# Dense SwiGLU gate and up products rewritten as 512-column float32r matmuls over an interleaved high/low activation tensor, with two PSUM banks per product and new evacuation steps

A Trainium2 kernel in raw Bass, reviewed for correctness before it was run.

## The reference

~~~python
import math
import jax, jax.numpy as jnp
from jax import lax
import numpy as np
D_MODEL = 1024
BATCH = 1
SEQ = 256
DEPTH = 2
CHUNK = 64
N_A = DEPTH // 2
N_B = DEPTH - N_A
N_DENSE = (DEPTH + 1) // 2
N_MOE = DEPTH // 2
CONV_WIDTH = 31
HEAD_DIM = 64
N_HEADS = D_MODEL // HEAD_DIM
N_KV_HEADS = 4
GROUP = N_HEADS // N_KV_HEADS
WINDOW_CHUNKS = 2
NUM_BUCKETS = 32
MAX_DISTANCE = 128
D_FF = 2816
N_EXPERTS = 8
TOP_K = 2
D_FF_EXPERT = 3584
EPS = 1e-6
kernel_name = "yoco_conformer_swa_sink_moe"
def rmsnorm(x, g):
    xf = x.astype(jnp.float32)
    y = xf * lax.rsqrt(jnp.mean(xf * xf, axis=-1, keepdims=True) + EPS) * g.astype(jnp.float32)
    return y.astype(x.dtype)
def layernorm(x, g, b):
    xf = x.astype(jnp.float32)
    mu = jnp.mean(xf, axis=-1, keepdims=True)
    var = jnp.mean(jnp.square(xf - mu), axis=-1, keepdims=True)
    y = (xf - mu) * lax.rsqrt(var + EPS) * g.astype(jnp.float32) + b.astype(jnp.float32)
    return y.astype(x.dtype)
def swiglu(t, w_gate, w_up, w_down):
    return (jax.nn.silu(t @ w_gate) * (t @ w_up)) @ w_down
def conformer_conv_module(h, pw1_w, pw1_b, dw_w, dw_b, ln_g, ln_b, pw2_w, pw2_b):
    u = h @ pw1_w + pw1_b
    a, gate = jnp.split(u, 2, axis=-1)
    u = a * jax.nn.sigmoid(gate)
    u = lax.conv_general_dilated(
        u, dw_w[:, None, :].astype(u.dtype),
        window_strides=(1,), padding=[(CONV_WIDTH - 1, 0)],
        dimension_numbers=("NWC", "WIO", "NWC"),
        feature_group_count=D_MODEL) + dw_b
    u = jax.nn.silu(layernorm(u, ln_g, ln_b))
    return u @ pw2_w + pw2_b
def t5_bucket(rel):
    nb = NUM_BUCKETS // 2
    ret = jnp.where(rel > 0, nb, 0)
    n = jnp.abs(rel)
    max_exact = nb // 2
    nf = jnp.maximum(n, 1).astype(jnp.float32)
    large = max_exact + (jnp.log(nf / max_exact) / math.log(MAX_DISTANCE / max_exact)
                         * (nb - max_exact)).astype(jnp.int32)
    large = jnp.minimum(large, nb - 1)
    return ret + jnp.where(n < max_exact, n, large)
def band(t):
    prev = jnp.pad(t, ((0, 0), (1, 0), (0, 0), (0, 0), (0, 0)))[:, :-1]
    return jnp.concatenate([prev, t], axis=2)
def sliding_window_sink_attention(h, k_band, v_band, w_q, sinks, w_o, rel_bias):
    B, S, _ = h.shape
    nc = S // CHUNK
    q = (h @ w_q).reshape(B, nc, CHUNK, N_KV_HEADS, GROUP, HEAD_DIM)
    scores = jnp.einsum("bcqkgd,bcjkd->bckgqj", q, k_band).astype(jnp.float32)
    scores = scores * (HEAD_DIM ** -0.5)
    qi = jnp.arange(CHUNK)[:, None]
    kj = jnp.arange(WINDOW_CHUNKS * CHUNK)[None, :]
    buckets = t5_bucket(kj - CHUNK - qi)
    bias = rel_bias.astype(jnp.float32)[buckets]
    bias = jnp.transpose(bias, (2, 0, 1)).reshape(N_KV_HEADS, GROUP, CHUNK, WINDOW_CHUNKS * CHUNK)
    valid = (jnp.arange(nc)[:, None] > 0) | (kj >= CHUNK)
    valid = valid[None, :, None, None, None, :]
    scores = jnp.where(valid, scores + bias, -1e30)
    s = sinks.astype(jnp.float32).reshape(N_KV_HEADS, GROUP)[None, None, :, :, None, None]
    m = jnp.maximum(jnp.max(scores, axis=-1, keepdims=True), s)
    p = jnp.exp(scores - m)
    probs = p / (jnp.sum(p, axis=-1, keepdims=True) + jnp.exp(s - m))
    out = jnp.einsum("bckgqj,bcjkd->bcqkgd", probs.astype(v_band.dtype), v_band)
    return out.reshape(B, S, N_HEADS * HEAD_DIM) @ w_o
def moe_swiglu(h, router_w, router_b, w_gate, w_up, w_down):
    B, S, D = h.shape
    t = h.reshape(B * S, D)
    logits = (t @ router_w).astype(jnp.float32) + router_b.astype(jnp.float32)
    top_v, top_i = lax.top_k(logits, TOP_K)
    gates = jax.nn.softmax(top_v, axis=-1)
    combine = jnp.sum(jax.nn.one_hot(top_i, N_EXPERTS, dtype=jnp.float32) * gates[..., None], axis=1)
    combine = combine.astype(t.dtype)
    out = jnp.zeros_like(t)
    for e in range(N_EXPERTS):
        out = out + combine[:, e:e + 1] * swiglu(t, w_gate[e], w_up[e], w_down[e])
    return out.reshape(B, S, D)
def setup_inputs(seed: int = 0) -> dict:
    key = jax.random.key(seed)
    ks = jax.random.split(key, 32)
    f32 = jnp.float32
    def nrm(k, shape, fan_in):
        return jax.random.normal(k, shape, f32) * (fan_in ** -0.5)
    def gain(k, shape):
        return jnp.ones(shape, f32) + 0.01 * jax.random.normal(k, shape, f32)
    def small(k, shape, scale=0.01):
        return scale * jax.random.normal(k, shape, f32)
    D = D_MODEL
    return {
        "x": jax.random.normal(ks[0], (BATCH, SEQ, D), f32),
        "norm_mix_g": gain(ks[1], (DEPTH, D)),
        "norm_ffn_g": gain(ks[2], (DEPTH, D)),
        "conv_pw1_w": nrm(ks[3], (N_A, D, 2 * D), D),
        "conv_pw1_b": small(ks[4], (N_A, 2 * D)),
        "conv_dw_w": nrm(ks[5], (N_A, CONV_WIDTH, D), CONV_WIDTH),
        "conv_dw_b": small(ks[6], (N_A, D)),
        "conv_ln_g": gain(ks[7], (N_A, D)),
        "conv_ln_b": small(ks[8], (N_A, D)),
        "conv_pw2_w": nrm(ks[9], (N_A, D, D), D),
        "conv_pw2_b": small(ks[10], (N_A, D)),
        "kv_norm_g": gain(ks[11], (D,)),
        "w_k": nrm(ks[12], (D, N_KV_HEADS * HEAD_DIM), D),
        "w_v": nrm(ks[13], (D, N_KV_HEADS * HEAD_DIM), D),
        "w_q": nrm(ks[14], (N_B, D, N_HEADS * HEAD_DIM), D),
        "attn_sinks": small(ks[15], (N_B, N_HEADS), 0.5),
        "w_o": nrm(ks[16], (N_B, N_HEADS * HEAD_DIM, D), N_HEADS * HEAD_DIM),
        "rel_bias": small(ks[17], (NUM_BUCKETS, N_HEADS), 0.5),
        "ffd_w_gate": nrm(ks[18], (N_DENSE, D, D_FF), D),
        "ffd_w_up": nrm(ks[19], (N_DENSE, D, D_FF), D),
        "ffd_w_down": nrm(ks[20], (N_DENSE, D_FF, D), D_FF),
        "moe_router_w": nrm(ks[21], (N_MOE, D, N_EXPERTS), D),
        "moe_router_b": small(ks[22], (N_MOE, N_EXPERTS)),
        "moe_w_gate": nrm(ks[23], (N_MOE, N_EXPERTS, D, D_FF_EXPERT), D),
        "moe_w_up": nrm(ks[24], (N_MOE, N_EXPERTS, D, D_FF_EXPERT), D),
        "moe_w_down": nrm(ks[25], (N_MOE, N_EXPERTS, D_FF_EXPERT, D), D_FF_EXPERT),
        "final_norm_g": gain(ks[26], (D,)),
    }
def reference(x, norm_mix_g, norm_ffn_g, conv_pw1_w, conv_pw1_b, conv_dw_w, conv_dw_b,
              conv_ln_g, conv_ln_b, conv_pw2_w, conv_pw2_b, kv_norm_g, w_k, w_v, w_q,
              attn_sinks, w_o, rel_bias, ffd_w_gate, ffd_w_up, ffd_w_down, moe_router_w,
              moe_router_b, moe_w_gate, moe_w_up, moe_w_down, final_norm_g):
    B, S, _ = x.shape
    nc = S // CHUNK
    k_band = None
    v_band = None
    for l in range(DEPTH):
        h = rmsnorm(x, norm_mix_g[l])
        if l < N_A:
            x = x + conformer_conv_module(h, conv_pw1_w[l], conv_pw1_b[l], conv_dw_w[l], conv_dw_b[l],
                                          conv_ln_g[l], conv_ln_b[l], conv_pw2_w[l], conv_pw2_b[l])
        else:
            if l == N_A:
                kv_in = rmsnorm(x, kv_norm_g)
                k_band = band((kv_in @ w_k).reshape(B, nc, CHUNK, N_KV_HEADS, HEAD_DIM))
                v_band = band((kv_in @ w_v).reshape(B, nc, CHUNK, N_KV_HEADS, HEAD_DIM))
            j = l - N_A
            x = x + sliding_window_sink_attention(h, k_band, v_band, w_q[j], attn_sinks[j], w_o[j], rel_bias)
        h = rmsnorm(x, norm_ffn_g[l])
        i = l // 2
        if l % 2 == 0:
            x = x + swiglu(h, ffd_w_gate[i], ffd_w_up[i], ffd_w_down[i])
        else:
            x = x + moe_swiglu(h, moe_router_w[i], moe_router_b[i], moe_w_gate[i], moe_w_up[i], moe_w_down[i])
    return rmsnorm(x, final_norm_g)
_drawn_inputs = setup_inputs
def setup_inputs(seed=0):
    import zlib
    import numpy as np
    out = dict(_drawn_inputs(seed))
    spreads = {}
    factors = {'kv_norm_g': 8.0,
     'attn_sinks': 64.0,
     'final_norm_g': 31.468,
     'conv_ln_b': 2.895,
     'moe_router_b': 8.0}
    for name, (base, spread) in spreads.items():
        noise = np.random.default_rng([zlib.crc32(name.encode()), seed]).standard_normal(out[name].shape)
        drawn = base * np.exp(spread * noise) if base else spread * noise
        out[name] = __import__('jax').numpy.asarray(drawn.astype(out[name].dtype))
    for name, factor in factors.items():
        out[name] = (out[name] * factor).astype(out[name].dtype)
    return out
~~~

## The kernel before

This version passed the check below.

Parts that the change does not touch are left out, as marked.

~~~python
import math
from contextlib import ExitStack
import numpy as np
import concourse.bass as bass
from concourse import mybir
P = 128
S = 256
D = 1024
TT = S // P
DC = D // P
HALF = 512
CONV = 31
CHUNK = 64
HEADS, KV_HEADS, HD = 16, 4, 64
GROUP = HEADS // KV_HEADS
BAND = 2 * CHUNK
BUCKETS = 32
DELTAS = CHUNK + BAND
F_DENSE, F_BLOCK = 2816, 256
FB = F_DENSE // F_BLOCK
E, F_EXP = 8, 3584
EB = F_EXP // HALF
EPS = 1e-6
UNIT = 2048
RING = 7
HUNIT = UNIT // 2
SPLITS = 4
# ... lines 28 to 30 left out
U_FFD = U_PW2 + PW2_UNITS
U_KV = U_FFD + FFD_UNITS
U_Q = U_KV + KV_UNITS
U_O = U_Q + Q_UNITS
U_MOE = U_O + O_UNITS
PASS_UNITS = 6 * EB
PASS_HALVES = 2 * PASS_UNITS
MAX_PASSES = 11
DVE_CHUNKS = 5
PE_CHUNKS = DC - DVE_CHUNKS
DIAGS = 16
SHARED_TAPS = 12
# ... lines 43 to 48 left out
ALU = mybir.AluOpType
ACT = mybir.ActivationFunctionType
AX = mybir.AxisListType
# ... lines 52 to 68 left out
    return order + [(c, w) for c in range(DVE_CHUNKS + 1, DC) for w in range(CONV)]
def vector_taps():
    order = [(c, w) for w in range(CONV) for c in (0, 1)]
    for i in range(CONV):
        order += [(2, i), (3, i)]
        if 7 <= i < 7 + SHARED_TAPS:
            order.append((4, i - 7))
    return order + [(c, w) for w in range(SHARED_TAPS, CONV) for c in (4, DVE_CHUNKS)]
def trunk(nc, x, norm_mix_g, norm_ffn_g, conv_pw1_w, conv_pw1_b, conv_dw_w, conv_dw_b, conv_ln_g,
          conv_ln_b, conv_pw2_w, conv_pw2_b, kv_norm_g, w_k, w_v, w_q, attn_sinks, w_o, rel_bias,
          ffd_w_gate, ffd_w_up, ffd_w_down, moe_router_w, moe_router_b, moe_w_gate, moe_w_up,
          moe_w_down, final_norm_g, bucket_onehot, out):
    ctx = ExitStack()
    with ctx:
        def sb(name, shape, dt=F32):
            return ctx.enter_context(nc.sbuf_tensor(name, shape, dt))
        def sem(name):
            return ctx.enter_context(nc.semaphore(name))
        ring = sb("ring", [P, RING, UNIT])
        wh = sb("wh", [P, SPLITS, HUNIT], F32R)
        wl = sb("wl", [P, SPLITS, HUNIT], F32R)
        high = sb("high", [P, CHUNK + DC * S], F32R)
        low = sb("low", [P, CHUNK + DC * S], F32R)
        ath = sb("ath", [P, 4, P], F32R)
        atl = sb("atl", [P, 4, P], F32R)
        hnl = sb("hnl", [P, TT, D], F32R)
        yh = sb("yh", [P, D], F32R)
        yl = sb("yl", [P, D], F32R)
        pick = sb("pick", [P, TT, P], F32R)
        placeT = sb("placeT", [P, S], F32R)
        gate_slot = sb("gate_slot", [P, 1])
        xg_rows = sb("xg_rows", [P, D])
        qh = sb("qh", [P, DC, S], F32R)
        ql = sb("ql", [P, DC, S], F32R)
        prob = sb("prob", [P, 2, TT, GROUP, BAND])
        bias = sb("bias", [P, 2, TT, GROUP, BAND])
        gB = sb("gB", [P, D])
        rw = sb("rw", [P, DC, E])
        nsinks = sb("nsinks", [P, HEADS])
        X = sb("X", [P, TT, D])
        R1 = sb("R1", [P, 2048])
        R2 = sb("R2", [P, DC * (S + CONV - 1)])
        R3 = sb("R3", [P, 3136])
        ident = sb("ident", [P, P])
        ones = sb("ones", [P, P])
        cv = sb("cv", [P, CV_ROWS])
        sinks = sb("sinks", [P, HEADS])
        rb = sb("rb", [P, E])
        ss = sb("ss", [P, 5, TT])
        ms = sb("ms", [P, 5, TT])
        rstd = sb("rstd", [P, 5, TT])
        mhalf = sb("mhalf", [P, TT])
        eps = sb("eps", [P, 1])
        warm = sb("warm", [P, 2])
        small = sb("small", [P, 236])
        tab = sb("tab", [P, 64], I32)
        PB = [ctx.enter_context(nc.psum_tensor(f"bank{b}", [P, HALF], F32)) for b in range(8)]
        scratch = nc.dram_tensor("bias_scratch", [HEADS, CHUNK, DELTAS], F32).ap()
        hT = R1[:, :].rearrange("p (k s) -> p k s", k=DC)
        hTh, hTl = (part[:, CHUNK:].rearrange("p (k s) -> p k s", k=DC) for part in (high, low))
        upad = R2[:, :].rearrange("p (k s) -> p k s", k=DC)
        sq = R2[:, 0:2048].rearrange("p (k s) -> p k s", k=DC)
        dw = R3[:, 2816:3072].rearrange("p (k w) -> p k w", k=DC)
        rows = R3[:, 0:1024]
        pw2_bias = R3[:, 0:1024]
        cvrows = R3[0:CV_ROWS, 1024:1152]
        sig = R3[:, 1024:1536].rearrange("p (b s) -> p b s", b=2)
        vA = R3[:, 1536:1536 + DVE_CHUNKS * S].rearrange("p (k s) -> p k s", k=DVE_CHUNKS)
        vB = R1[:, 0:PE_CHUNKS * S].rearrange("p (k s) -> p k s", k=PE_CHUNKS)
        taps = prob[:, :, :, :, :].rearrange("p b t h k -> p (b t h) k")
        ln_std = R1[:, 1024:1280]
        ln_rstd = R1[:, 1280:1536]
        diag = R3[:, 2560:2816].rearrange("p (t c) -> p t c", t=TT)
        onehot = R3[0:BUCKETS, 1152:1152 + DELTAS]
        relb = R3[0:BUCKETS, 1344:1344 + HEADS]
        bias_rows = small[0:HEADS, 0:DELTAS]
        facth = ath[:, :, :].rearrange("p (c t) s -> p c (t s)", c=2)
        factl = atl[:, :, :].rearrange("p (c t) s -> p c (t s)", c=2)
        def fact_parts(i):
            return (qh[:, 0:2, :], ql[:, 0:2, :]) if i == FB - 1 else (facth, factl)
        fsil = R3[:, 0:1024].rearrange("p (b c) -> p b c", b=2)
        fact = R3[:, 1024:2048].rearrange("p (b j s) -> p b j s", b=2, j=2)
        QT = R2[:, 0:2048].rearrange("p (k s) -> p k s", k=DC)
        KT = R3[:, 0:CHUNK + KV_HEADS * S]
        KTg = KT[:, CHUNK:].rearrange("p (j a s) -> p j a s", j=2, a=2)
        VB = R3[:, 1088:2112].rearrange("p (c d) -> p c d", c=4)
        probT = R1[:, :].rearrange("p (b t h q) -> p b t h q", b=2, t=TT, h=GROUP)
        softm = small[:, 0:192].rearrange("p (g v t h) -> p g v t h", g=KV_HEADS, v=6, t=TT)
        xgh = low[:, CHUNK:CHUNK + D].rearrange("p (k s) -> p k s", k=DC)
        xgl = low[:, CHUNK + D:CHUNK + 2 * D].rearrange("p (k s) -> p k s", k=DC)
        hn = prob[:, :, :, :, :].rearrange("p b t h k -> p b (t h k)")
        hnh = high[:, CHUNK:CHUNK + TT * D].rearrange("p (t d) -> p t d", t=TT)
        hrT = R2[:, 0:2048].rearrange("p (k s) -> p k s", k=DC)
        act = R3[:, 0:512]
        pickg = R3[:, 1280:1536].rearrange("p (t s) -> p t s", t=TT)
        iota = R3[:, 2816:3072]
        tri = R3[:, 2368:2496]
        iota_i = R3[:, 2112:2368].bitcast(I32)
        gF = R2[:, 0:1024]
        def col(a, n=TT * E):
            return small[:, a:a + n]
        def by_tile(a):
            return col(a).rearrange("p (t e) -> p t e", t=TT)
        logit, best, first, second = by_tile(0), by_tile(16), by_tile(32), by_tile(48)
        bestf, mask, rankm, comb = by_tile(64), by_tile(80), by_tile(96), by_tile(112)
        gap, gexp, g1, g2 = col(128, 2), col(130, 2), col(132, 2), col(134, 2)
        over, cum, wide, extra = col(136, 8), col(144, 8), col(152, 8), col(160, 4)
        tabf = col(200, 36)
        best_i = tab[:, 40:56].bitcast(U32).rearrange("p (t e) -> p t e", t=TT)
        slot_in = [sem(f"slot_in{i}") for i in range(RING)]
        units_used = sem("units_used")
        x_in = [sem(f"x_in{t}") for t in range(TT)]
        params_in = sem("params_in")
# ... lines 182 to 203 left out
        diag_ready = sem("diag_ready")
        xT_done = sem("xT_done")
        hT_act = sem("hT_act")
        hT_dve = sem("hT_dve")
        sig_ready = sem("sig_ready")
        glu_ready = sem("glu_ready")
        tap_act = sem("tap_act")
        tap_used = sem("tap_used")
        dwT = sem("dwT")
        v_ready = sem("v_ready")
        mean_done = sem("mean_done")
        vc_ready = sem("vc_ready")
        sq_ready = sem("sq_ready")
        var_done = sem("var_done")
        std_ready = sem("std_ready")
        vn_ready = sem("vn_ready")
        s_ready = sem("s_ready")
        tile_done = sem("tile_done")
        x_upd = sem("x_upd")
        dve = sem("dve_chain")
        fsil_ready = sem("fsil_ready")
        fact_ready = sem("fact_ready")
        k_evicted = sem("k_evicted")
        v_evicted = sem("v_evicted")
        kv_pads = sem("kv_pads")
        router_in = sem("router_in")
        scores_done = sem("scores_done")
        biased = sem("biased")
        nmax_ready = sem("nmax_ready")
        exp_done = sem("exp_done")
        rden_ready = sem("rden_ready")
        prob_ready = sem("prob_ready")
        pT_done = sem("pT_done")
        pT_act = sem("pT_act")
        pv_done = sem("pv_done")
        o_ready = sem("o_ready")
        hn_ready = sem("hn_ready")
        hnh_ready = sem("hnh_ready")
        hnl_ready = sem("hnl_ready")
        hrT_done = sem("hrT_done")
        hrT_act = sem("hrT_act")
        hrT_dve = sem("hrT_dve")
        logits_done = sem("logits_done")
# ... lines 247 to 290 left out
        def half_no(n, h):
            return 2 * (n - U_FFD) + h
        def product_done(eng, n, later=0):
            if n < U_FFD:
                eng.wait_ge(units_used, n + 1)
            else:
                eng.wait_ge(halves_used, later * PASS_HALVES + half_no(n, 1) + 1)
        dense_at = {u: U_FFD + n for n, u in enumerate(dense_units())}
        expert_at = {u: U_MOE + n for n, u in enumerate(expert_units())}
        def ring_half(n, h):
            return slot(n)[:, h * HUNIT:(h + 1) * HUNIT]
        def place(n, h):
            return half_no(n, h) % SPLITS
        def split_done(eng, n, h, later=0):
            eng.wait_ge(wl_ready, later * PASS_HALVES + half_no(n, h) + 1)
        def v_chunk(c):
# ... lines 307 to 317 left out
        A_X, B_X, C_X = 4, 8, 12
        NORM_X = [0, A_X, B_X, C_X, None]
# ... lines 320 to 394 left out
        def _(pool):
# ... lines 396 to 428 left out
            pool.affine_select(out=tri, in_=tri, compare_op=ALU.is_gt, fill=0.0, base=0,
                               pattern=[[1, P]], channel_multiplier=-1).then_inc(consts, 1)
            pool.memset(KT[:, 0:CHUNK], 0.0).then_inc(kv_pads, 1)
            pool.memset(VB[0:64, 0, :], 0.0).then_inc(kv_pads, 1)
            pool.wait_ge(bias_out, 16)
# ... lines 434 to 439 left out
            def cut_bias(g):
                pool.wait_ge(bias_in[g], 64)
                pool.memset(bias[0:64, g % 2, 0, :, 0:CHUNK], -1e30).then_inc(bias_cut, 1)
            load_bias(0)
            load_bias(1)
# ... lines 445 to 463 left out
        def _(sa):
# ... lines 465 to 521 left out
            for t in range(TT):
                for part, (lo, hi) in enumerate(((0, DVE_CHUNKS), (DVE_CHUNKS, DC))):
                    sa.wait_ge(vc_ready, 2 * t + part + 1)
                    sa.activation(tokens(sq[:, lo:hi, :], t), tokens(vA if part == 0 else vB, t),
                                  ACT.Square).then_inc(sq_ready, 1)
            for t in range(TT):
                sa.wait_ge(var_done, t + 1)
                sa.activation(ln_std[:, t * P:(t + 1) * P], PB[3 - t][:, 0:P], ACT.Sqrt,
                              bias=eps[:, 0:1]).then_inc(std_ready, 1)
            sa.activation(warm[:, 1:2], eps[:, 0:1], ACT.Silu).then_inc(tables, 1)
            for t in range(TT):
                for c in range(DC):
                    sa.wait_ge(vn_ready, 2 * t + (1 if c < DVE_CHUNKS else 2))
                    sa.activation(tokens(sq[:, c, :], t), tokens(v_chunk(c), t), ACT.Silu,
                                  bias=cv[:, CV_LNB + c:CV_LNB + c + 1],
                                  scale=cv[:, CV_LNG + c:CV_LNG + c + 1]).then_inc(s_ready, 1)
            def high_parts(n, later=0):
                for h in range(2):
                    if n >= U_MOE or half_no(n, h) >= SPLITS:
                        sa.wait_ge(halves_used, later * PASS_HALVES + (half_no(n, h) - SPLITS + 1))
                    if h == 0:
                        landed(sa, n, later)
                    sa.copy(wh[:, place(n, h), :], ring_half(n, h)).then_inc(wh_ready, 1)
            def norm_high(n, dst, gain):
                for k in range(DC):
                    sa.wait_ge(xT_done, 4 * n + k // 2 + 1)
                    sa.mul(dst[:, k, :], xT_bank(k), cv[:, gain + k:gain + k + 1]).then_inc(h_high, 1)
            def fact_high(i):
                if 0 < i < FB - 1:
                    product_done(sa, dense_at["d", i - 1])
                sa.wait_ge(fact_ready, i + 1)
                sa.copy(fact_parts(i)[0], fact[:, i % 2]).then_inc(facth_ready, 1)
            high_parts(dense_at["g", 0])
            high_parts(dense_at["u", 0])
            norm_squares(1, R1)
            norm_high(1, hTh, CV_FFN0)
            for i in range(FB):
                product_done(sa, dense_at["g", i])
                if i >= 2:
                    sa.wait_ge(fact_ready, i - 1)
                sa.activation(fsil[:, i % 2, :], PB[4][:, :], ACT.Silu).then_inc(fsil_ready, 1)
                if i:
                    high_parts(dense_at["d", i - 1])
                if i + 1 < FB:
                    high_parts(dense_at["g", i + 1])
                fact_high(i)
                if i + 1 < FB:
                    high_parts(dense_at["u", i + 1])
            high_parts(dense_at["d", FB - 1])
            high_parts(U_KV)
            norm_squares(2, R1)
            norm_high(2, hTh, CV_KV)
            high_parts(U_KV + 1)
            for k in range(DC):
                if k % 2 == 0:
                    sa.wait_ge(h_low, DC + k + 2)
                sa.mul(qh[:, k, :], xT_bank(k), cv[:, CV_MIX1 + k:CV_MIX1 + k + 1]).then_inc(q_high, 1)
            high_parts(U_Q)
            product_done(sa, U_KV)
            for a in range(2):
                sa.copy(KTg[64 * a:64 * a + 64, :, 1, :],
                        PB[0][64:128, :].rearrange("p (j s) -> p j s", j=2)).then_inc(k_evicted, 1)
            sa.wait_ge(v_evicted, 3)
            sa.copy(VB[:, 1:4:2, :], PB[1][:, :].rearrange("p (c d) -> p c d", c=2)).then_inc(v_evicted, 1)
            high_parts(U_Q + 1)
            def queries(g):
# ... lines 588 to 597 left out
            def probs_T(g):
                for t in range(TT):
                    sa.wait_ge(pT_done, TT * g + t + 1)
                    sa.copy(probT[:, g % 2, t], PB[own_bank(g) + t][:, :]).then_inc(pT_act, 1)
            queries(0)
            high_parts(U_Q + 2)
# ... lines 604 to 624 left out
            def token_high(t):
                sa.wait_ge(hn_ready, t + 1)
                sa.wait_ge(rstd_ready, 3 * TT + t + 1)
                sa.mul(hnh[:, t, :], hn[:, t, :], rstd[:, 3, t:t + 1]).then_inc(hnh_ready, 1)
            norm_square(3, 0, R1)
            router_in_T(0)
# ... lines 631 to 637 left out
            def take_rows(i):
                for half in range(2):
                    sa.wait_ge(rows_done, 2 * i + half + 1)
                    sa.copy(xg_rows[:, half * HALF:(half + 1) * HALF], PB[5 + half][:, :]).then_inc(rows_ready, 1)
            def take_xg(i):
                for q in range(2):
                    sa.wait_ge(gathered, 2 * i + q + 1)
                    sa.copy(xgh[:, 4 * q:4 * q + 4, :], PB[5 + q][:, :].rearrange("p (k s) -> p k s", k=4))\
                        .then_inc(xgh_ready, 1)
            def split_high(i, kind, b):
                for part in range(2):
                    high_parts(expert_at[kind, b, part], i)
            def silu(i, b):
                product_done(sa, expert_at["g", b, 1], i)
                sa.activation(act, PB[0][:, :], ACT.Silu).then_inc(sil_ready, 1)
            def act_high(i, b):
                sa.wait_ge(actT_done, i * EB + (b + 1))
                sa.copy(ath[:, :, :], PB[2][:, :].rearrange("p (j s) -> p j s", j=4)).then_inc(ath_ready, 1)
            def expert_pass(i, last):
                split_high(i, "u", 0)
# ... lines 658 to 663 left out
                sa.wait_ge(place_done, i + 1)
                sa.copy(placeT[:, :], PB[7][:, 0:S]).then_inc(place_ready, 1)
                sa.copy(gate_slot[:, :], PB[7][:, S:S + 1]).then_inc(place_ready, 1)
                for b in range(2, EB):
                    split_high(i, "g", b)
# ... lines 669 to 698 left out
        def _(pe):
            used = [0]
            def consume(ins):
                used[0] += 1
                ins.then_inc(units_used, 1)
            def keep_busy(bank, n):
                for _ in range(n):
                    pe.matmul(PB[bank][:, 0:P], ident[:, :], ident[:, :], start=True, stop=True)
# ... lines 707 to 718 left out
            def h_ready(n, k):
                pe.wait_ge(hT_dve if k // 2 % 2 else hT_act, 4 * n + k // 4 * 2 + k % 2 + 1)
            norm_T(0)
            pe.wait_ge(taps_in, 32)
# ... lines 723 to 766 left out
            for t in range(TT):
                for c in range(DC):
                    pe.wait_ge(sq_ready, 2 * t + (1 if c < DVE_CHUNKS else 2))
                    mm = pe.matmul(PB[3 - t][:, 0:P], ones[:, :], tokens(sq[:, c, :], t), start=(c == 0),
                                   stop=(c == DC - 1))
# ... lines 772 to 788 left out
            def three_passes(out_bank, a, b, start, stop, **kw):
                for n, (lhs, rhs) in enumerate(((a[0], b[0]), (a[1], b[0]), (a[0], b[1]))):
                    mm = pe.matmul(out_bank, lhs, rhs, start=start and n == 0, stop=stop and n == 2, **kw)
                return mm
            def parts(n, h, cols):
                return wh[:, place(n, h), cols], wl[:, place(n, h), cols]
            def column_product(n, banks, act_parts, ready):
                for h in range(2):
                    split_done(pe, n, h)
                    for q in range(4):
                        k = 4 * h + q
                        ready(k)
                        for c in range(2):
                            mm = three_passes(banks(c), parts(n, h, slice(q * S + c * P, q * S + (c + 1) * P)),
                                              (act_parts[0][:, k, :], act_parts[1][:, k, :]),
                                              k == 0 and c == 0, k == DC - 1, skip_group_check=True)
                    mm.then_inc(halves_used, 1)
            def row_product(n, banks, act_parts, first, last):
                order = [(h, t) for h in range(2) for t in range(TT)]
                if last:
                    order = [(h, t) for t in range(TT) for h in range(2)]
                for h, t in order:
                    if t == 0:
                        split_done(pe, n, h)
                    for half in range(2):
                        mm = three_passes(banks(t, half)[:, :],
                                          [a[:, h, t * P:(t + 1) * P] for a in act_parts],
                                          parts(n, h, slice(half * HALF, (half + 1) * HALF)),
                                          first and h == 0, last and h == 1)
                    if t == 1:
                        mm.then_inc(halves_used, 1)
                    elif last and h == 1:
                        mm.then_inc(tile_done, 1)
            norm_T(1)
            def dense_in(i):
                for kind, bank, free in (("g", 4, fsil_ready), ("u", 5, fact_ready)):
                    if i:
                        pe.wait_ge(free, i)
                    elif kind == "g":
                        pe.wait_ge(h_low, 2)
                    def ready(k):
                        if i == 0 and kind == "g":
                            pe.wait_ge(h_low, k + 1)
                    column_product(dense_at[kind, i], lambda c: PB[bank][:, c * S:(c + 1) * S], (hTh, hTl), ready)
            def dense_out(i):
                pe.wait_ge(factl_ready, i + 1)
                if i == 0:
                    pe.wait_ge(x_upd, A_X)
                row_product(dense_at["d", i], x_bank, fact_parts(i), i == 0, i == FB - 1)
            dense_in(0)
            for i in range(1, FB):
                dense_in(i)
                dense_out(i - 1)
            dense_out(FB - 1)
            norm_T(2)
            pe.wait_ge(x_upd, B_X)
            def kv_input(k):
                pe.wait_ge(h_low, DC + k + 1)
            column_product(U_KV, lambda j: PB[0][:, j * S:(j + 1) * S], (hTh, hTl), kv_input)
            for t in range(TT):
                for k in range(DC):
                    if t == 0 and k % 4 == 0:
                        split_done(pe, U_KV + 1, k // 4)
                    mm = three_passes(PB[1][:, t * S:(t + 1) * S], (tokens(hTh[:, k, :], t), tokens(hTl[:, k, :], t)),
                                      parts(U_KV + 1, k // 4, slice(k % 4 * S, (k % 4 + 1) * S)),
                                      k == 0, k == DC - 1)
            mm.then_inc(halves_used, 2)
            def query_product(g):
                if g >= 2:
                    pe.wait_ge(q_ready, g - 1)
                elif g == 1:
                    pe.wait_ge(k_evicted, 4)
                def ready(k):
                    if g == 0:
                        pe.wait_ge(q_low, k + 1)
# ... lines 864 to 941 left out
            pe.matmul(PB[2][:, E:2 * E], tri, mask[:, 1, :], start=True, stop=False)
            pe.matmul(PB[2][:, E:2 * E], ones[:, :], mask[:, 0, :], start=False, stop=True).then_inc(rank_done, 1)
            pe.matmul(PB[3][:, 0:E], ones[:, :], mask[:, 0, :], start=True, stop=False)
            pe.matmul(PB[3][:, 0:E], ones[:, :], mask[:, 1, :], start=False, stop=True).then_inc(counts_done, 1)
            keep_busy(7, 4)
            def gather(i):
# ... lines 948 to 955 left out
            def gather_T(i):
                for q in range(2):
# ... lines 958 to 961 left out
                    mm.then_inc(gathered, 1)
            def expert_in(i, kind, b):
                bank = PB[0 if kind == "g" else 1]
                if b:
                    pe.wait_ge(sil_ready if kind == "g" else act_ready, i * EB + b)
                for part in range(2):
                    n = expert_at[kind, b, part]
                    if kind == "g" and b == 0:
                        pe.wait_ge(xgl_ready, 2 * i + (part + 1))
                    for h in range(2):
                        split_done(pe, n, h, i)
                        for q in range(2):
                            k = 4 * part + 2 * h + q
                            mm = three_passes(bank[:, :], (xgh[:, k, :], xgl[:, k, :]),
                                              parts(n, h, slice(q * HALF, (q + 1) * HALF)), k == 0, k == DC - 1)
                        mm.then_inc(halves_used, 1)
            def expert_out(i, b, parts_of=range(2)):
                pe.wait_ge(atl_ready, i * EB + (b + 1))
                for part in parts_of:
                    n = expert_at["d", b, part]
                    for h in range(2):
                        split_done(pe, n, h, i)
                        j = 2 * part + h
                        for half in range(2):
                            mm = three_passes(PB[3 + half][:, :], (ath[:, j, :], atl[:, j, :]),
                                              parts(n, h, slice(half * HALF, (half + 1) * HALF)),
                                              b == 0 and j == 0, b == EB - 1 and j == 3)
                        mm.then_inc(halves_used, 1)
            def transpose_act(i, b):
                pe.wait_ge(act_ready, i * EB + (b + 1))
                for j in range(4):
                    mm = pe.transpose(PB[2][:, j * P:(j + 1) * P], act[:, j * P:(j + 1) * P], ident[:, :])
                mm.then_inc(actT_done, 1)
            def combine(i, t, banks=(5, 6)):
                for half in range(2):
                    if t == 0:
# ... lines 998 to 1044 left out
        def _(ve):
            chain = [0]
            def link(ins):
                chain[0] += 1
                ins.then_inc(dve, 1)
                ve.wait_ge(dve, chain[0])
            def mean_square(n, t):
# ... lines 1052 to 1065 left out
            def add_mix(n, t):
# ... lines 1067 to 1070 left out
                for half in range(2):
                    xs = X[:, t, half * HALF:(half + 1) * HALF]
                    ve.tensor_tensor(xs, x_bank(t, half)[:, :], xs, ALU.add).then_inc(x_upd, 1)
            mean_square(0, 0)
            mean_square(0, 1)
# ... lines 1076 to 1089 left out
            for t in range(TT):
                ve.tensor_tensor(X[:, t, :], X[:, t, :], pw2_bias, ALU.add).then_inc(x_biased, 1)
            ve.wait_ge(cv_ready, 2)
            def glu(c):
                ve.wait_ge(sig_ready, c + 1)
                ve.scalar_tensor_tensor(out=upad[:, c, CONV - 1:], in0=PB[c // 2 % 2][:, (c % 2) * S:(c % 2 + 1) * S],
                                        scalar=cv[:, CV_PW1B + c:CV_PW1B + c + 1], in1=sig[:, c % 2, :],
                                        op0=ALU.add, op1=ALU.mult).then_inc(glu_ready, 1)
            def conv_tap(c, w):
                v = v_chunk(c)
# ... lines 1100 to 1111 left out
            for m, (c, w) in enumerate(vector_taps()):
# ... lines 1113 to 1121 left out
                if w == CONV - 1:
                    ins.then_inc(v_dve, 1)
                else:
                    ins.then_inc(dve, 1)
                    chain[0] += 1
                    tap_at[c] = chain[0]
# ... lines 1128 to 1134 left out
            for t in range(TT):
# ... lines 1136 to 1141 left out
                ve.tensor_tensor(tokens(vB, t), tokens(vB, t), spread(r, 1, PE_CHUNKS), ALU.mult)\
                    .then_inc(vn_ready, 1)
            def low_parts(n, later=0):
                for h in range(2):
                    ve.wait_ge(wh_ready, later * PASS_HALVES + (half_no(n, h) + 1))
# ... lines 1147 to 1151 left out
                    if k % 2 == 0:
                        norm_parts[0] += 2
                        ve.wait_ge(h_high, norm_parts[0])
                    ve.scalar_tensor_tensor(out=low_part[:, k, :], in0=xT_bank(k), scalar=cv[:, gain + k:gain + k + 1],
                                            in1=high_part[:, k, :].bitcast(F32), op0=ALU.mult,
                                            op1=ALU.subtract).then_inc(h_low, 1)
            ve.wait_ge(router_in, 32)
            ve.tensor_tensor(rw[:, :, :], rw[:, :, :],
                             spread(cv[:, CV_FFN1:CV_FFN1 + DC].rearrange("p (k a) -> p k a", a=1), 2, E),
                             ALU.mult).then_inc(rwg_ready, 1)
            ve.wait_ge(late_in, 32)
            ve.tensor_scalar(nsinks[:, :], sinks[:, :], -1.0, None, ALU.mult).then_inc(nsinks_ready, 1)
            low_parts(dense_at["g", 0])
            low_parts(dense_at["u", 0])
            ve.wait_ge(x_biased, 2)
            for t in range(TT):
                add_mix(1, t)
                mean_square(1, t)
                scale_diag(1, t)
            norm_low(hTh, hTl, CV_FFN0)
            for i in range(FB):
                if i:
                    low_parts(dense_at["d", i - 1])
                else:
                    low_parts(dense_at["g", 1])
                product_done(ve, dense_at["u", i])
                ve.wait_ge(fsil_ready, i + 1)
                ve.tensor_tensor(fact[:, i % 2].rearrange("p j s -> p (j s)"), PB[5][:, :], fsil[:, i % 2, :],
                                 ALU.mult).then_inc(fact_ready, 1)
                if 0 < i < FB - 1:
                    low_parts(dense_at["g", i + 1])
                ve.wait_ge(facth_ready, i + 1)
                ve.tensor_tensor(fact_parts(i)[1], fact[:, i % 2], fact_parts(i)[0].bitcast(F32), ALU.subtract)\
                    .then_inc(factl_ready, 1)
                if i + 1 < FB:
                    low_parts(dense_at["u", i + 1])
            low_parts(dense_at["d", FB - 1])
            low_parts(U_KV)
            for t in range(TT):
                add_mix(2, t)
                mean_square(2, t)
                scale_diag(2, t)
            norm_low(hTh, hTl, CV_KV)
            low_parts(U_KV + 1)
            for k in range(DC):
                if k % 2 == 0:
                    ve.wait_ge(q_high, k + 2)
                ve.scalar_tensor_tensor(out=ql[:, k, :], in0=xT_bank(k), scalar=cv[:, CV_MIX1 + k:CV_MIX1 + k + 1],
                                        in1=qh[:, k, :].bitcast(F32), op0=ALU.mult, op1=ALU.subtract)\
                    .then_inc(q_low, 1)
            low_parts(U_Q)
            product_done(ve, U_KV)
            for a in range(2):
                ve.tensor_copy(KTg[64 * a:64 * a + 64, :, 0, :],
# ... lines 1206 to 1219 left out
            def softmax_front(g):
# ... lines 1221 to 1225 left out
                for r in range(2):
                    ve.tensor_tensor(prob[:, g % 2, :, r::2, :],
                                     PB[own_bank(g) + r][:, :].rearrange("p (t h k) -> p t h k", t=TT, h=2),
                                     bias[:, g % 2, :, r::2, :], ALU.add).then_inc(biased, 1)
                ve.wait_ge(biased, 2 * g + 2)
                link(ve.tensor_reduce(softm[:, g, 0], prob[:, g % 2], AX.X, ALU.max))
# ... lines 1232 to 1235 left out
                ve.wait_ge(nmax_ready, 2 * g + 1)
                ve.tensor_tensor(softm[:, g, 2], softm[:, g, 1], sk, ALU.add).then_inc(nmax_ready, 1)
            def softmax_sum(g):
                ve.wait_ge(exp_done, g + 1)
# ... lines 1240 to 1294 left out
            choose(1)
            ve.tensor_tensor(mask, first, second, ALU.add).then_inc(mask_ready, 1)
            ve.tensor_tensor(gap.rearrange("p (t a) -> p t a", a=1), best[:, :, 1:2], best[:, :, 0:1], ALU.subtract)\
                .then_inc(dgap, 1)
# ... lines 1299 to 1304 left out
            for t in range(TT):
                ins = ve.tensor_scalar(pick[:, t, :], iota[:, 0:P], rankm[:, t, 0:1], None, ALU.is_equal)
            ins.then_inc(slots_ready, 1)
            ve.wait_ge(counts_done, 1)
            ve.wait_ge(dgap, 1)
            def first_gates():
# ... lines 1311 to 1318 left out
                for t in range(TT):
                    ins = ve.tensor_scalar(pickg[:, t, :], iota[:, 0:P], rankm[:, t, 0:1], comb[:, t, 0:1],
                                           ALU.is_equal, ALU.mult)
                ins.then_inc(gates_ready, 1)
            def pick_slots(e, r0):
                for t in range(TT):
                    ins = ve.tensor_scalar(pick[:, t, :], iota[:, bass.ds(r0, P)], rankm[:, t, bass.ds(e, 1)], None,
                                           ALU.is_equal)
                ins.then_inc(slots_ready, 1)
                for t in range(TT):
                    ins = ve.tensor_scalar(pickg[:, t, :], iota[:, bass.ds(r0, P)], rankm[:, t, bass.ds(e, 1)],
                                           comb[:, t, bass.ds(e, 1)], ALU.is_equal, ALU.mult)
                ins.then_inc(gates_ready, 1)
            def slots(i):
                e = ve.value_load(tab[0:1, bass.ds(i, 1)], min_val=0, max_val=E - 1)
                r0 = ve.value_load(tab[0:1, bass.ds(i + 16, 1)], min_val=0, max_val=P)
                pick_slots(e, r0)
            def take_xg(i):
                for q in range(2):
                    ve.wait_ge(xgh_ready, 2 * i + q + 1)
                    ve.tensor_tensor(xgl[:, 4 * q:4 * q + 4, :], PB[5 + q][:, :].rearrange("p (k s) -> p k s", k=4),
                                     xgh[:, 4 * q:4 * q + 4, :].bitcast(F32), ALU.subtract).then_inc(xgl_ready, 1)
            def split_low(i, kind, b):
                for part in range(2):
                    low_parts(expert_at[kind, b, part], i)
# ... lines 1344 to 1364 left out
            def gate_up(i, b):
                ve.wait_ge(sil_ready, i * EB + (b + 1))
                product_done(ve, expert_at["u", b, 1], i)
                ve.tensor_tensor(act, PB[1][:, :], act, ALU.mult).then_inc(act_ready, 1)
            def add_share(i, t, banks=(5, 6)):
                for half in range(2):
                    ve.wait_ge(o_done, i * 4 + (2 * t + half + 1))
                    xs = X[:, t, half * HALF:(half + 1) * HALF]
                    ve.tensor_tensor(xs, PB[banks[half]][:, :], xs, ALU.add).then_inc(o_added, 1)
            def expert_pass(i, last):
                gate_up(i, 0)
# ... lines 1376 to 1440 left out
_INS = ["x", "norm_mix_g", "norm_ffn_g", "conv_pw1_w", "conv_pw1_b", "conv_dw_w", "conv_dw_b", "conv_ln_g",
# ... lines 1442 to 1444 left out
def kernel(**inputs):
# ... lines 1446 to 1450 left out
    args = [nc.dram_tensor(n, a.shape, mybir.dt.from_np(a.dtype), kind="ExternalInput").ap()
            for n, a in arrays.items()]
    out = nc.dram_tensor("out", (1, S, D), F32, kind="ExternalOutput").ap()
# ... lines 1454 to 1457 left out
~~~

## The change

The dense gate and up products are emulated in float32 by splitting weights and activations into high and low float32r parts. The change interleaves both activation parts in one tensor `both`. One 512-column matmul per high weight block then covers high times high and high times low, and a second 256-column matmul adds low times high. Each product now fills two banks (4 and 5 for gate, 6 and 7 for up). ScalarE copies the right halves to `frest`, VectorE adds them to the left halves, and SiLU and the gating product follow.

~~~diff
--- before.py
+++ after.py
@@ -86,10 +86,9 @@
             return ctx.enter_context(nc.semaphore(name))
         ring = sb("ring", [P, RING, UNIT])
         wh = sb("wh", [P, SPLITS, HUNIT], F32R)
         wl = sb("wl", [P, SPLITS, HUNIT], F32R)
-        high = sb("high", [P, CHUNK + DC * S], F32R)
-        low = sb("low", [P, CHUNK + DC * S], F32R)
+        both = sb("both", [P, CHUNK + 2 * DC * S], F32R)
         ath = sb("ath", [P, 4, P], F32R)
         atl = sb("atl", [P, 4, P], F32R)
         hnl = sb("hnl", [P, TT, D], F32R)
         yh = sb("yh", [P, D], F32R)
@@ -124,9 +123,10 @@
         tab = sb("tab", [P, 64], I32)
         PB = [ctx.enter_context(nc.psum_tensor(f"bank{b}", [P, HALF], F32)) for b in range(8)]
         scratch = nc.dram_tensor("bias_scratch", [HEADS, CHUNK, DELTAS], F32).ap()
         hT = R1[:, :].rearrange("p (k s) -> p k s", k=DC)
-        hTh, hTl = (part[:, CHUNK:].rearrange("p (k s) -> p k s", k=DC) for part in (high, low))
+        hTb = both[:, CHUNK:].rearrange("p (k a s) -> p k a s", k=DC, a=2)
+        hTh, hTl = hTb[:, :, 0, :], hTb[:, :, 1, :]
         upad = R2[:, :].rearrange("p (k s) -> p k s", k=DC)
         sq = R2[:, 0:2048].rearrange("p (k s) -> p k s", k=DC)
         dw = R3[:, 2816:3072].rearrange("p (k w) -> p k w", k=DC)
         rows = R3[:, 0:1024]
@@ -147,18 +147,19 @@
         def fact_parts(i):
             return (qh[:, 0:2, :], ql[:, 0:2, :]) if i == FB - 1 else (facth, factl)
         fsil = R3[:, 0:1024].rearrange("p (b c) -> p b c", b=2)
         fact = R3[:, 1024:2048].rearrange("p (b j s) -> p b j s", b=2, j=2)
+        frest = R2[:, 0:2048].rearrange("p (b a c s) -> p b a c s", b=2, a=2, c=2)
         QT = R2[:, 0:2048].rearrange("p (k s) -> p k s", k=DC)
         KT = R3[:, 0:CHUNK + KV_HEADS * S]
         KTg = KT[:, CHUNK:].rearrange("p (j a s) -> p j a s", j=2, a=2)
         VB = R3[:, 1088:2112].rearrange("p (c d) -> p c d", c=4)
         probT = R1[:, :].rearrange("p (b t h q) -> p b t h q", b=2, t=TT, h=GROUP)
         softm = small[:, 0:192].rearrange("p (g v t h) -> p g v t h", g=KV_HEADS, v=6, t=TT)
-        xgh = low[:, CHUNK:CHUNK + D].rearrange("p (k s) -> p k s", k=DC)
-        xgl = low[:, CHUNK + D:CHUNK + 2 * D].rearrange("p (k s) -> p k s", k=DC)
+        xgh = both[:, CHUNK + 2 * D:CHUNK + 3 * D].rearrange("p (k s) -> p k s", k=DC)
+        xgl = both[:, CHUNK + 3 * D:CHUNK + 4 * D].rearrange("p (k s) -> p k s", k=DC)
         hn = prob[:, :, :, :, :].rearrange("p b t h k -> p b (t h k)")
-        hnh = high[:, CHUNK:CHUNK + TT * D].rearrange("p (t d) -> p t d", t=TT)
+        hnh = both[:, CHUNK:CHUNK + TT * D].rearrange("p (t d) -> p t d", t=TT)
         hrT = R2[:, 0:2048].rearrange("p (k s) -> p k s", k=DC)
         act = R3[:, 0:512]
         pickg = R3[:, 1280:1536].rearrange("p (t s) -> p t s", t=TT)
         iota = R3[:, 2816:3072]
@@ -221,8 +222,10 @@
         tile_done = sem("tile_done")
         x_upd = sem("x_upd")
         dve = sem("dve_chain")
         fsil_ready = sem("fsil_ready")
+        frest_ready = sem("frest_ready")
+        fsum_ready = sem("fsum_ready")
         fact_ready = sem("fact_ready")
         k_evicted = sem("k_evicted")
         v_evicted = sem("v_evicted")
         kv_pads = sem("kv_pads")
@@ -558,11 +561,17 @@
             for i in range(FB):
                 product_done(sa, dense_at["g", i])
                 if i >= 2:
                     sa.wait_ge(fact_ready, i - 1)
-                sa.activation(fsil[:, i % 2, :], PB[4][:, :], ACT.Silu).then_inc(fsil_ready, 1)
+                for c in range(2):
+                    sa.copy(frest[:, i % 2, 0, c, :], PB[4 + c][:, S:]).then_inc(frest_ready, 1)
                 if i:
                     high_parts(dense_at["d", i - 1])
+                sa.wait_ge(fsum_ready, i + 1)
+                sa.activation(fsil[:, i % 2, :], fsil[:, i % 2, :], ACT.Silu).then_inc(fsil_ready, 1)
+                product_done(sa, dense_at["u", i])
+                for c in range(2):
+                    sa.copy(frest[:, i % 2, 1, c, :], PB[6 + c][:, S:]).then_inc(frest_ready, 1)
                 if i + 1 < FB:
                     high_parts(dense_at["g", i + 1])
                 fact_high(i)
                 if i + 1 < FB:
@@ -818,19 +827,31 @@
                     if t == 1:
                         mm.then_inc(halves_used, 1)
                     elif last and h == 1:
                         mm.then_inc(tile_done, 1)
+            def wide_product(n, banks, ready):
+                for h in range(2):
+                    split_done(pe, n, h)
+                    for q in range(4):
+                        k = 4 * h + q
+                        ready(k)
+                        for c in range(2):
+                            wide, narrow = parts(n, h, slice(q * S + c * P, q * S + (c + 1) * P))
+                            pe.matmul(banks[c][:, :], wide, hTb[:, k, :, :].rearrange("p a s -> p (a s)"),
+                                      start=(k == 0), stop=False)
+                            mm = pe.matmul(banks[c][:, 0:S], narrow, hTh[:, k, :], start=False, stop=(k == DC - 1))
+                    mm.then_inc(halves_used, 1)
             norm_T(1)
             def dense_in(i):
-                for kind, bank, free in (("g", 4, fsil_ready), ("u", 5, fact_ready)):
+                for kind, bank, free in (("g", 4, fsum_ready), ("u", 6, fact_ready)):
                     if i:
                         pe.wait_ge(free, i)
                     elif kind == "g":
                         pe.wait_ge(h_low, 2)
                     def ready(k):
                         if i == 0 and kind == "g":
                             pe.wait_ge(h_low, k + 1)
-                    column_product(dense_at[kind, i], lambda c: PB[bank][:, c * S:(c + 1) * S], (hTh, hTl), ready)
+                    wide_product(dense_at[kind, i], (PB[bank], PB[bank + 1]), ready)
             def dense_out(i):
                 pe.wait_ge(factl_ready, i + 1)
                 if i == 0:
                     pe.wait_ge(x_upd, A_X)
@@ -1169,17 +1190,25 @@
                 mean_square(1, t)
                 scale_diag(1, t)
             norm_low(hTh, hTl, CV_FFN0)
             for i in range(FB):
+                product_done(ve, dense_at["g", i])
+                for c in range(2):
+                    ve.wait_ge(frest_ready, 4 * i + c + 1)
+                    ins = ve.tensor_tensor(fsil[:, i % 2, c * S:(c + 1) * S], PB[4 + c][:, 0:S], frest[:, i % 2, 0, c, :],
+                                           ALU.add)
+                ins.then_inc(fsum_ready, 1)
                 if i:
                     low_parts(dense_at["d", i - 1])
-                else:
-                    low_parts(dense_at["g", 1])
                 product_done(ve, dense_at["u", i])
+                for c in range(2):
+                    ve.wait_ge(frest_ready, 4 * i + 2 + c + 1)
+                    link(ve.tensor_tensor(fact[:, i % 2, c, :], PB[6 + c][:, 0:S], frest[:, i % 2, 1, c, :], ALU.add))
                 ve.wait_ge(fsil_ready, i + 1)
-                ve.tensor_tensor(fact[:, i % 2].rearrange("p j s -> p (j s)"), PB[5][:, :], fsil[:, i % 2, :],
+                ve.tensor_tensor(fact[:, i % 2].rearrange("p j s -> p (j s)"),
+                                 fact[:, i % 2].rearrange("p j s -> p (j s)"), fsil[:, i % 2, :],
                                  ALU.mult).then_inc(fact_ready, 1)
-                if 0 < i < FB - 1:
+                if i < FB - 1:
                     low_parts(dense_at["g", i + 1])
                 ve.wait_ge(facth_ready, i + 1)
                 ve.tensor_tensor(fact_parts(i)[1], fact[:, i % 2], fact_parts(i)[0].bitcast(F32), ALU.subtract)\
                     .then_inc(factl_ready, 1)
~~~

## The check

The check is the build for the chip, then a run in the instruction-level simulator with its race detector on. The run must end, and the outputs must be finite and agree with the reference within bounds. The ways it can end:

A. it passes
B. a data race: two accesses to the same memory (SBUF, PSUM or DRAM) that nothing orders, a PSUM bank conflict among them
C. a semaphore race: a wait that different increments can meet, or an increment or clear that is not ordered with a wait and can change what the wait sees
D. deadlock or hang: instructions wait on each other for ever, whether the build finds the cycle, the simulator stops, or the run times out
E. NaN or inf turns up in an output or on the way
F. wrong values: finite, but they differ from the reference by more than the check allows
G. a read of memory that was never written or still holds another tile's data, or an access out of bounds
H. the build refuses the kernel: no space, an operand or instruction that the hardware rules do not allow, or a check of the builder such as low-precision accumulation
I. the chip stops the program with an error

## The review, before the run

**PSUM banks on the first trip (highest risk).** Before `dense_in(0)`, `norm_T(1)` leaves eight transposed chunks in PSUM. ScalarE (`norm_high`) and VectorE (`norm_low`) read them through `xT_bank(k)`.

The definition of `xT_bank` is not shown, but other lines fix it closely:
- `sa.wait_ge(xT_done, 4 * n + k // 2 + 1)` means two chunks per bank, so four banks.
- The old guard `pe.wait_ge(h_low, 2)` before writing bank 4 is stricter than `ready(0)`. That makes sense only if bank 4 holds chunks 0 and 1.
- K and V go to banks 0 and 1 while the query split may still read `xT_bank`, so those two are excluded.
- Gate and up now take banks 4 to 7 while `dense_out` accumulates in four `x_bank` banks, so `x_bank` is 0 to 3.

The transposes therefore sit in banks 4 to 7, and bank 5 holds a later pair, most likely chunks 2 and 3.

The old gate product wrote only bank 4 while `h_low` climbed. Bank 5 was first written by the up product, after `h_low >= 8`.

The new `wide_product` loops `for c in range(2)` inside each `k`. At k=0, c=1 it issues `pe.matmul(banks[c][:, :], wide, ...)` with `start=True` into all 512 columns of `PB[5]`. PE has then waited only for `h_low >= 2`. That proves chunks 0 and 1 were consumed and proves nothing about chunk 2 onwards.

ScalarE may be in `sa.mul(dst[:, k, :], xT_bank(k), ...)` for chunk 2 or 3 at that moment. VectorE cannot yet have read them for `h_low` 3 and 4. This is an unordered PE write against ScalarE and VectorE reads of one bank, and it also destroys the data. The guard would need `h_low >= 4` if bank 5 holds chunks 2 and 3. The up product is safe because all eight chunks are consumed by then.

**Later trips, same banks.** Gate waits `fsum_ready >= i`. That increment follows VectorE's reads of both left halves and its waits for ScalarE's two copies. Up waits `fact_ready >= i`, which follows the same pattern. Safe.

**frest_ready counts.** ScalarE adds four per trip. VectorE waits for 4i+1, 4i+2, 4i+3 and 4i+4. They match.

**frest, fsil and fact reuse.** ScalarE waits `fact_ready >= i - 1` before refilling parity i%2, so trip i-2 is finished. `fact` is rewritten only after `facth_ready` of the earlier trips. The in-place multiply on `fact` follows the two `link` waits. Safe.

**R2 alias.** `frest` overlays `upad`/`sq`, whose last reader is pw2 on PE. ScalarE writes after gate product 0, which PE issues later. `QT` comes after the dense block. Safe.

**Deadlock.** The split order on both engines stays g0, u0, g1, u1, d0, g2, and so on. `high_parts(g, i+1)` needs at most the up product of trip i, which ScalarE has already awaited. `high_parts(d, i-1)` needs the gate product of trip i, also awaited. VectorE's later `low_parts(g, 1)` closes no cycle. No hang found.

**Layout.** `hTb[:, k]` is contiguous, so the 512-wide view is valid and one output fills exactly one bank. `hnh`, `xgh` and `xgl` occupy disjoint ranges of `both`. A hidden leftover use of `high` or `low` would break the build, but every alias shown was updated.

**Accumulation.** `start` at k=0 covers the whole bank, and the narrow product accumulates on columns already written. Columns 256 to 511 never receive a matmul with `stop=True`, and `skip_group_check` is absent. The Trainium skill's PSUM page says the last flag has no hardware effect, but a group check might object.

**Numerics.** The three terms equal the old three passes. No concern.

The place that deserves the least trust is the first write of `PB[5]` under `pe.wait_ge(h_low, 2)`.

A 5%, B 80%, C 1%, D 2%, E 1%, F 4%, G 1%, H 5%, I 1%.

Forecast: B.

## The result

The version failed with a data race.

~~~text
PsumBankConflict: PSUM bank conflict (core 0): PE WRITE(bank5) and the earlier DVE READ(bank5) both use PSUM bank 5, partitions 0-31, and nothing orders them: the earlier instruction is DVE instruction #223 and engine PE is only synchronized with DVE instructions through #221. Two engines may not access one 2048-byte PSUM bank within the same 32-partition quadrant at the same time, reads included and whether or not their bytes overlap (here partitions 0-127 on DVE and 0-127 on PE): the bank is one single-ported RAM per partition and the hardware does not arbitrate. On trn2 the NEFF runs to completion and NRT reports TRAINIUM_NC_ERROR_TYPE_PSUM_COLLISION (NRT_EXEC_COMPLETED_WITH_ERR, code 1004), a colliding read can return corrupted data and a colliding Activation or DVE write is mostly dropped; measured for every pairing of a PE write, an Activation read or write and a DVE read or write in one block, clean across quadrants and across banks. Order the two with a semaphore wait, or put them on different banks. (neuron-cc's scheduler fences such pairs, in a pass concourse does not run; Tile serializes the accesses to each PSUM bank.)
Prior Instruction I-7123 : DVE TensorScalarPtr out=[dt.float32r@both_set+1856:[[4160, 128], [1, 256]]] in=[dt.float32@bank5_set+256:[[512, 128], [1, 256]], dt.float32@cv_set+19:[[80, 128], [1, 1]], dt.float32@both_set+1600:[[4160, 128], [1, 256]]] op0=AluOpType.mult reverse0=False op1=AluOpType.subtract reverse1=False apply_transpose=False is_tensor_scalar_addr=False is_scalar_tensor_tensor=True is_tensor_tensor_scan=False negate_second_output=False  update:S[h_low]++1
Current Instruction I-3129 :  PE Matmult out=[dt.float32@bank5_set:[[512, 128], [1, 512]]] in=[dt.float32r@both_set+64:[[4160, 128], [1, 512]], dt.float32r@wh_set+128:[[4096, 128], [1, 128]]] start_tensor_calc=True stop_tensor_calc=False tile_size=(128, 128) tile_position=(0, 0) 
~~~

## The repair

A later version passed the same check. Against the failing version:

~~~diff
--- before.py
+++ after.py
@@ -840,19 +840,19 @@
                                       start=(k == 0), stop=False)
                             mm = pe.matmul(banks[c][:, 0:S], narrow, hTh[:, k, :], start=False, stop=(k == DC - 1))
                     mm.then_inc(halves_used, 1)
             norm_T(1)
             def dense_in(i):
                 for kind, bank, free in (("g", 4, fsum_ready), ("u", 6, fact_ready)):
                     if i:
                         pe.wait_ge(free, i)
                     elif kind == "g":
-                        pe.wait_ge(h_low, 2)
+                        pe.wait_ge(h_low, 4)
                     def ready(k):
                         if i == 0 and kind == "g":
                             pe.wait_ge(h_low, k + 1)
                     wide_product(dense_at[kind, i], (PB[bank], PB[bank + 1]), ready)
             def dense_out(i):
                 pe.wait_ge(factl_ready, i + 1)
                 if i == 0:
                     pe.wait_ge(x_upd, A_X)
                 row_product(dense_at["d", i], x_bank, fact_parts(i), i == 0, i == FB - 1)
~~~

## Why

The fault is a guard that was correct for one bank and was left unchanged when the product came to use two. `norm_T(1)` leaves eight transposed chunks in PSUM. ScalarE reads each through `xT_bank(k)` in `norm_high`, and VectorE reads it again in `norm_low`, which then raises `h_low`. PE may write a bank only after both readers are done with it.

The tool message fixes which chunk was involved.
- The DVE instruction writes `both_set+1856`. In the new layout chunk k, part a starts at 64 + 512k + 256a, and 64 + 1536 + 256 = 1856, so this is the low part of chunk 3.
- Its other operand, `both_set+1600`, is the high part of chunk 3.
- Its PSUM input is `bank5_set+256`, so chunk 3 lies in the right half of bank 5. By `xT_done`'s `k // 2`, chunk 2 shares that bank.

The PE instruction reads `both_set+64` over 512 columns, so k = 0. Its stationary operand is `wh_set+128`, and 128 = q·256 + c·128 gives q = 0, c = 1. It is the first write of `PB[5]`, the `wide` matmul with `start=(k == 0)`. The trip must be i = 0. Later gate trips wait for `fsum_ready`, which VectorE raises only after the whole of `norm_low`.

Before that matmul PE has passed `pe.wait_ge(h_low, 2)` and `ready(0)`, which asks for only 1. PE is therefore ordered behind the reads of chunks 0 and 1 and no further. This agrees with the message: PE is synchronized through #221, and the chunk 3 read is #223.

The old code survived with the same guard because `column_product` wrote only bank 4 while `ready(k)` raised the wait to 8. Bank 5 was first touched by the up product, after all eight chunks. `wide_product` puts `for c in range(2)` inside each k, so bank 5 is written at k = 0.

The repair is one line, `pe.wait_ge(h_low, 4)` in place of 2. The fourth increment comes from the chunk 3 read itself, the last read of bank 5 in `norm_low`. It covers ScalarE too, because `norm_low` waits on `h_high` before each pair of chunks. That makes 4 before chunk 2 if `norm_parts` starts at 0; its definition is left out.

This is a cure: the last read of the transposed chunks in bank 5 now precedes the gate product's first write there. It cannot block, since `norm_low` finishes on VectorE before anything there waits for the gate product. `ready(0)` to `ready(3)` become redundant on that trip. The up product needed no change: banks 6 and 7 are first written after `ready(7)` has demanded 8.

`frest`, `fsum_ready`, the in-place multiply on `fact`, the moved `low_parts` calls and the merged `both` tensor are not part of the fault. The repaired version keeps them all and passes.

The evidence does not settle whether any data was damaged in the failing run. The tool names the DVE read as the earlier access and stops there. The matching hazard against ScalarE follows from the code but is not in the message.

## On a chip

Yes, harm is possible on a chip: the Trainium skill's PSUM page says a TensorE write and a VectorE read of one bank and quadrant at once raise `PSUM_COLLISION` (status 1004) and that colliding reads mostly return wrong data. By the code, a PE write that came before the reads would also overwrite chunks 2 and 3 with product values. Whether the two meet in a given run depends on timing, which nothing shown settles.

## The review in hindsight

The forecast and the cause were right. The deciding step compared the order of bank writes: "The old gate product wrote only bank 4 while `h_low` climbed", while the new loop reaches `PB[5]` at k=0, c=1. That bank 5 holds a later pair of chunks, which the review inferred from the waits and the banks in use, is borne out by `bank5_set+256` being read for chunk 3. The proposed `h_low >= 4` is the repair.

One sentence holds only in the case named just before it, with ScalarE still in chunk 2 or 3: "VectorE cannot yet have read them for `h_low` 3 and 4." Outside that case a `wait_ge` is a lower bound, so VectorE may already have read them, and the tool in fact lists the chunk 3 read as the earlier access. For the same reason "it also destroys the data" matters only if the write comes before the reads have finished. The fault is the missing order, whichever access comes first.

The doubt about columns 256 to 511 lacking a `stop=True` matmul is closed: the repaired version keeps those lines and passes.

## What to carry to other kernels

When a product is widened from one PSUM bank to several, work out again for each bank which earlier readers must be finished before its first write, and check the number in every guard against the last of them. A loop that interleaves banks inside the contraction touches all of them at the first step, so per-step waits that used to protect later banks may come too late. Take a `wait_ge` only as a lower bound: what neither it nor any other ordering proves is unordered, even if it usually happens early enough.
